# A change to a kernel

A Trainium2 kernel in Tile. Each change is traced through the code before it is run; then its result is given, and at the end why.

## The inputs

From the reference program:

~~~python
D_MODEL = 1024
BATCH = 1
SEQ = 256
DEPTH = 1
CHUNK = 64
Q_BLOCK = 128
MIX_WIDTH = D_MODEL
HG_WIDTH = MIX_WIDTH // 2
HG_HEADS = 4
HG_DK = HG_WIDTH // HG_HEADS
FOX_WIDTH = MIX_WIDTH - HG_WIDTH
FOX_HEADS = 8
FOX_DH = FOX_WIDTH // FOX_HEADS
IN_COLS = 4 * HG_WIDTH + 3 * FOX_WIDTH + FOX_HEADS
N_EXPERT_GROUPS = 4
EXPERTS_PER_GROUP = 4
N_EXPERTS = N_EXPERT_GROUPS * EXPERTS_PER_GROUP
TOP_K = 2
EXPERT_HIDDEN = D_MODEL // 2
NORM_EPS = 1e-6
NEG_INF = -1e30
DEPTH_2 = 2
RMS_EPS = 1e-6
D_FF = 2816
SSD_WIDTH = D_MODEL
SSD_HEADDIM = 64
SSD_HEADS = SSD_WIDTH // SSD_HEADDIM
SSD_GROUPS = 2
SSD_HPG = SSD_HEADS // SSD_GROUPS
SSD_STATE = 128
SSD_CONV = 5
SSD_CHUNK = 128
SSD_XBC = SSD_WIDTH + 2 * SSD_GROUPS * SSD_STATE
MLA_HEADS = 8
MLA_Q_LORA = D_MODEL // 4
MLA_KV_LORA = D_MODEL // 8
MLA_NOPE = 64
MLA_ROPE = 32
MLA_QK = MLA_NOPE + MLA_ROPE
MLA_V = 64
MLA_WIDTH = MLA_HEADS * MLA_V
ROPE_BASE = 10000.0
ATTN_BLOCK = 128
CONV_WIDTH = D_MODEL // 2
CONV_K = 3
def setup_inputs(seed=0):
    out = dict(first_inputs(seed))
    for name, value in second_inputs(seed + 1).items():
        if name != "x":
            out[name + "_2"] = value
    return out
def setup_inputs(seed=0):
    import zlib
    import numpy as np
    out = dict(_drawn_inputs(seed))
    spreads = {}
    factors = {'hg_norm': 2.831,
     'b_expert': 3.204,
     'mla_q_norm_2': 2.732,
     'mla_k_head_norm_2': 2.678,
     'b_group': 3.161}
    for name, (base, spread) in spreads.items():
        noise = np.random.default_rng([zlib.crc32(name.encode()), seed]).standard_normal(out[name].shape)
        drawn = base * np.exp(spread * noise) if base else spread * noise
        out[name] = __import__('jax').numpy.asarray(drawn.astype(out[name].dtype))
    for name, factor in factors.items():
        out[name] = (out[name] * factor).astype(out[name].dtype)
    return out
~~~

## The kernel

This version passes the check below. Parts that the changes do not touch are left out, as marked.

~~~python
import math
from contextlib import ExitStack
import numpy as np
import concourse.bacc as bacc
import concourse.bass as bass
import concourse.tile as tile
from concourse import bass_utils, mybir
F32 = mybir.dt.float32
F32R = mybir.dt.float32r
BF16 = mybir.dt.bfloat16
I32 = mybir.dt.int32
AF = mybir.ActivationFunctionType
# ... lines 13 to 15 left out
P = 128
# ... lines 17 to 20 left out
CH = 2048
# ... lines 22 to 27 left out
NMORE = 4
# ... lines 29 to 44 left out
def _colstacked(parts):
    off, outs, pos = {}, [], 0
    for name, a in parts:
        off[name] = (pos, a.shape[1])
        outs.append(a)
        pos += a.shape[1]
    return off, np.ascontiguousarray(np.concatenate(outs, axis=1))
def layout(inp):
# ... lines 53 to 66 left out
    for nm in ("ffn1", "ffn2"):
        for l in range(2):
            g, u, d = (f[f"{nm}_w_{s}_2"][l] for s in ("gate", "up", "down"))
# ... lines 70 to 72 left out
            for i in range(11):
                for j in (2 * i, 2 * i + 1):
                    ch.append(np.concatenate([gt[j], ut[j]], axis=1))
                ch.append(dn[i])
# ... lines 77 to 93 left out
    cp = [("final", _cols(f["final_norm"])), ("attn_norm", _cols(f["attn_norm"])), ("ffn_norm", _cols(f["ffn_norm"])),
# ... lines 95 to 115 left out
    rp.append(("final", f["final_norm"]))
# ... lines 117 to 120 left out
COL_SIZES = [("final", 8), ("attn_norm", 8), ("ffn_norm", 8), ("lb0", 4), ("lb1", 4), ("hg_norm", 1), ("fox_norm", 1),
# ... lines 122 to 129 left out
ROW_SIZES.append(("final", 1024))
# ... lines 131 to 138 left out
def constants():
# ... lines 140 to 150 left out
          ("inv", np.tile((10000.0 ** (-np.arange(16, dtype=np.float32) / np.float32(16))).astype(np.float32), (P, 1)))]
    c["cf"] = np.concatenate([a for _, a in fc], axis=1).astype(np.float32)
    lev = []
    for L in (1, 2, 4, 8, 16, 32, 64):
        s, t = i[:, None], i[None, :]
        lev.append(((s // (2 * L) == t // (2 * L)) & (s % (2 * L) < L) & (t % (2 * L) >= L)).astype(np.int32))
    c["lev"] = np.concatenate(lev, axis=1).astype(np.int32)
    return c
CF_OFF, CF_N = _offsets([("ident", 128), ("incl", 128), ("excl", 128), ("low", 128), ("lowi", 128),
                           ("esel", 16), ("w4", 4), ("half8", 32), ("iota", 128), ("inv", 16)])
class Weights:
    def __init__(self, sub):
        self.sub, self.hi, self.lo = sub, [], []
    def __call__(self, a, n):
        i, o = divmod(a, self.sub)
        return self.hi[i][:, o:o + n], self.lo[i][:, o:o + n]
class Kern:
    def __init__(self, tc, ctx, io):
        self.tc, self.nc, self.ctx, self.io = tc, tc.nc, ctx, io
        nc = self.nc
        ep = lambda *a, **k: ctx.enter_context(tc.tile_pool(*a, **k))
        self.const = ep(name="const", bufs=1)
        self.res = ep(name="res", bufs=1)
        self.act = ep(name="act", bufs=1)
        self.wp = ep(name="wp", bufs=1)
        self.sm = ep(name="sm", bufs=3)
        self.ps = ep(name="ps", bufs=1, space=PSUM)
        self.X = [self.res.tile([P, D], F32, name=f"X{t}") for t in range(TB)]
        self.cf = self.const.tile([P, CF_N], F32, name="cf")
        self.colt = self.const.tile([P, COL_N], F32, name="colt")
        self.rowt = self.const.tile([P, ROW_N - D], F32, name="rowt")
        with tc.high_priority(offset=100000):
# ... lines 183 to 189 stand in the diff
    def half_X(self, h):
        s = slice(h * 512, (h + 1) * 512)
        for t in range(TB):
            self.nc.sync.dma_start(self.X[t][:, s], self.io["x"][t][:, s])
    def small_inputs(self):
        nc, rows = self.nc, self.io["rows"]
        nc.sync.dma_start(self.colt[:, 24:], self.io["cols"][:, 24:])
        nc.sync.dma_start(self.cf[:, P:], self.io["cf"][:, P:])
        nc.sync.dma_start(self.rowt, bass.AP(tensor=rows.tensor, offset=rows.offset, ap=[[0, P], [1, ROW_N - D]]))
    def cfs(self, n):
        o, s = CF_OFF[n]
        return self.cf[:, o:o + s]
    def col(self, n, i=None):
        o, s = COL_OFF[n]
        return self.colt[:, o:o + s] if i is None else self.colt[:, o + i:o + i + 1]
    def row(self, n):
        o, m = ROW_OFF[n]
        return self.rowt[:, o:o + m]
    def bank(self, tag="wk", bufs=None):
        return self.ps.tile([P, 512], F32, name=tag, tag=tag, bufs=bufs or 4)
    def load(self, ap, n=CH, sub=1024, eng=None):
        nc = self.nc
        w = Weights(sub)
        with self.tc.high_priority(offset=AHEAD):
            if self.ready:
                raw = self.ready.pop(0)
            else:
                raw = self.raw()
                for a in range(0, n, sub if self.fine else n):
                    s = slice(a, a + (sub if self.fine else n))
                    nc.sync.dma_start(raw[:, s], ap[:, s])
            for a in range(0, n, sub):
                hi = self.wp.tile([P, 1024], F32R, name="hi", tag="hi", bufs=5)
                lo = self.wp.tile([P, 1024], F32R, name="lo", tag="lo", bufs=5)
                s = slice(a, a + sub)
                nc.scalar.copy(hi[:, :sub], raw[:, s])
                (eng or nc.vector).tensor_tensor(lo[:, :sub], raw[:, s], hi[:, :sub].bitcast(F32), op=OP.subtract)
                w.hi.append(hi)
                w.lo.append(lo)
        return w
    def mm3(self, out, ah, al, bh, bl, start, stop):
        nc = self.nc
        nc.tensor.matmul(out, ah, bh, start=start, stop=False)
        nc.tensor.matmul(out, ah, bl, start=False, stop=False)
        nc.tensor.matmul(out, al, bh, start=False, stop=stop)
    def rsqrt(self, out, ss, scale, n, pool=True):
        nc = self.nc
        v = self.sm.tile([P, 32], F32, name="rsv")[:, :n]
        nc.vector.tensor_scalar(v, ss, scale, EPS, op0=OP.mult, op1=OP.add)
        if n <= 2 and pool:
            nc.gpsimd.tensor_tensor(out, v, self.nhalf[:, :n], op=OP.pow)
            return
        y = self.sm.tile([P, 32], F32, name="rsy")[:, :n]
        c = self.sm.tile([P, 32], F32, name="rsc")[:, :n]
        self.newton(out, v, y, c)
    def newton(self, out, v, y, c):
        nc = self.nc
        nc.vector.tensor_scalar(c.bitcast(I32), v.bitcast(I32), 1, None, op0=OP.logical_shift_right)
        nc.vector.tensor_scalar(y.bitcast(I32), c.bitcast(I32), -1.0, float(0x5F3759DF), op0=OP.mult, op1=OP.add)
        for i in range(3):
            nc.vector.tensor_tensor(c, y, y, op=OP.mult)
            nc.vector.scalar_tensor_tensor(c, c, -0.5, v, op0=OP.mult, op1=OP.mult)
            nc.vector.scalar_tensor_tensor(out if i == 2 else y, c, 1.5, y, op0=OP.add, op1=OP.mult)
    def urgent(self):
        return self.tc.high_priority(offset=URGENT)
    def add_to_X(self, t, n, ps, scale):
        x = self.X[t][:, n * 512:(n + 1) * 512]
        with self.urgent():
# ... lines 258 to 270 left out
    def half_parts(self, h):
        out = []
        for n in "hl":
            a = self.act.tile([P, 4, T], F32R, name=f"x{n}{h}", tag=f"x{n}{h}")
            out.append([a[:, i] for i in range(4)])
        return out
    def enter(self, h):
        gain = self.gains[0]
        if gain is None:
# ... lines 280 to 284 left out
        hi, lo = self.half_parts(h)
        xh += hi
        xl += lo
        for k, ps in self.half_T(h):
            with self.urgent():
                for j in range(2):
                    g = self.fin[:, k + j:k + j + 1] if gain == "fin" else self.col(gain, k + j)
                    s = slice(j * T, (j + 1) * T)
# ... lines 293 to 295 left out
        if h == 1:
            self.gains.pop(0)
    def inv_rms(self, pool=True):
        nc = self.nc
        ss = self.sm.tile([P, 2, TB], F32, name="ss")
        inv = self.sm.tile([P, TB], F32, name="inv")
        for n in range(2):
            for t in range(TB):
                junk = self.act.tile([P, 512], BF16, name="junk")
                nc.scalar.activation(junk, self.X[t][:, n * 512:(n + 1) * 512], AF.Square, accum_out=ss[:, n, t:t + 1])
        nc.vector.tensor_tensor(ss[:, 0], ss[:, 0], ss[:, 1], op=OP.add)
        self.rsqrt(inv, ss[:, 0], 1.0 / D, TB, pool)
        return inv
    def bcast(self, inv, pool=None):
        nc = self.nc
        ps = self.bank("acc")
        for t in range(TB):
            nc.tensor.matmul(ps[:, t * P:(t + 1) * P], inv[:, t:t + 1].to_broadcast([P, P]), self.ident,
                             start=True, stop=True)
        o = self.act.tile([P, T], F32, name="invb")
        nc.scalar.copy(o, ps[:, :T])
        return o
    def ffn(self, w, final=False):
        with self.tc.tile_pool(name="ffn", bufs=1) as fp:
            self._ffn(fp, self.io[w], final)
    def final_norm(self, fp):
        nc, rows = self.nc, self.io["rows"]
        row = fp.tile([P, D], F32, name="final")
        nc.scalar.dma_start(row, bass.AP(tensor=rows.tensor, offset=rows.offset + ROW_OFF["final"][0],
                                         ap=[[0, P], [1, D]]))
        inv = self.inv_rms()
        for t in range(TB):
            nc.vector.scalar_tensor_tensor(self.X[t], self.X[t], inv[:, t:t + 1], row, op0=OP.mult, op1=OP.mult)
        inv1 = self.inv_rms()
        nc.vector.tensor_tensor(inv, inv, inv1, op=OP.mult)
        return inv
    def _ffn(self, fp, ap, final):
        nc = self.nc
# ... lines 334 to 348 stand in the diff
                                        invb.unsqueeze(1).to_broadcast([P, 2, T]), op=OP.mult)
            else:
                nc.vector.tensor_tensor(gu[:, 0], gate[:, :T], invb, op=OP.mult)
                nc.vector.tensor_tensor(gu[:, 1], up[:, :T], invb, op=OP.mult)
            sg = fp.tile([P, T], F32, name="sg", bufs=2)
            nc.scalar.activation(sg, gu[:, 0], AF.Silu)
            h = fp.tile([P, T], F32, name="h", bufs=2)
            nc.vector.tensor_tensor(h, gu[:, 1], sg, op=OP.mult)
            hh = fp.tile([P, T], F32R, name="hh", bufs=4)
            hl = fp.tile([P, T], F32R, name="hl", bufs=4)
            nc.scalar.copy(hh, h)
            nc.vector.tensor_sub(hl, h, hh.bitcast(F32))
            return hh, hl
        def gate_up(j):
            w = self.load(ap[3 * (j // 2) + j % 2])
# ... lines 364 to 370 stand in the diff
                for t in range(TB):
                    ts = slice(t * P, (t + 1) * P)
                    if i == 10 and n == 1 and t == 1:
                        self.enter(0)
                    for j in range(2):
                        hh, hl = hs[j]
                        self.mm3(acc[t][n], hh[:, ts], hl[:, ts], *w(j * 1024 + n * 512, 512),
# ... lines 378 to 388 stand in the diff
                down(j // 2 - 1, hs[:2], acc)
                hs = hs[2:]
    def block1(self):
        self.n512 = 6
        with self.tc.tile_pool(name="blk1", bufs=1) as mp:
            self._block1(mp)
    def projA(self, w_ap, xh, xl, tag="wk", between=None):
        ps = [self.bank(tag) for _ in range(TB)]
        for c in range(2):
            w = self.load(w_ap[c])
            for k in range(4):
                kk = c * 4 + k
                for t in range(TB):
                    ts = slice(t * P, (t + 1) * P)
                    self.mm3(ps[t], xh[kk][:, ts], xl[kk][:, ts], *w(k * 512, 512), kk == 0, kk == KT - 1)
                if k % 2 and between is not None:
                    between(c * 4 + k)
        return ps
    def _block1(self, mp):
        nc, io = self.nc, self.io
        win, wout = io["win"], io["wout"]
        lev = mp.tile([P, 7 * P], I32, name="lev")
        v = mp.tile([P, TB, 512], F32, name="hv")
        self.enter(0)
        xh, xl = self.xT
# ... lines 414 to 419 left out
        self.fine = True
        ps = self.projA(win[4:6], xh, xl, "acc", between)
        self.fine = False
        with self.tc.high_priority(offset=AHEAD):
            self.small_inputs()
            nc.sync.dma_start(lev, io["lev"])
        self.setup()
        inv = self.inv_rms()
        for t in range(TB):
            nc.scalar.activation(v[:, t], ps[t], AF.Copy, scale=inv[:, t:t + 1])
        invb = self.bcast(inv)
        iv2 = invb.unsqueeze(1).to_broadcast([P, 2, T])
# ... lines 432 to 447 left out
        f = mp.tile([P, 4, T], F32, name="hf", tag="C", bufs=2)
# ... lines 449 to 453 left out
        cum = self.fox_cum(mp, xh, xl, invb)
# ... lines 455 to 478 left out
        logits, turn, values = self.fox_steps(mp, fq, fk, fv, cum, fo)
# ... lines 480 to 487 left out
        turn(0)
        def during_values(k):
            u = k // 2 + 2
            logits(u)
            turn(u - 1)
            if u % 2:
                step()
        def during_gate(k):
            if k == 1:
                turn(5)
# ... lines 498 to 504 left out
        ps = self.projA(win[12:14], xh, xl, "acc", during_values)
# ... lines 506 to 508 left out
        ps = self.projA(win[6:8], xh, xl, "acc", during_gate)
        post = []
        gates = mp.tile([P, TB, 512], F32, name="hg", tag="fq")
        for t in range(TB):
# ... lines 513 to 517 left out
            post.append(g)
        self.slots = [s for h in range(2) for s in zip(*self.half_parts(h))]
# ... lines 520 to 530 left out
        self.head_norm(mp, o, 4, P, post=post)
        acc = [[self.bank("acc") for _ in range(2)] for _ in range(TB)]
        ops = self.head_T(mp, fo, 8, 64, lambda i: self.col("fox_norm"))
        self.out_proj(acc, wout, 2, ops, True, False)
        ops = self.head_T(mp, o, 4, P, lambda i: hgn)
        def tail(n, t):
            self.add_to_X(t, n, acc[t][n], 1.0)
            self.moe_enter(n, t)
        self.out_proj(acc, wout, 0, ops, False, True, tail)
# ... lines 540 to 560 left out
    def hgrn_factors(self, mp, H, li):
# ... lines 562 to 565 left out
        C = mp.tile([P, 4, T], F32, name="C", tag="C", bufs=2)
# ... lines 567 to 574 left out
    def hgrn_scores(self, H, li, C):
        nc = self.nc
        S, SX, lev = H["S"], H["SX"], H["lev"]
        if li == 0:
# ... lines 579 to 581 left out
            nc.scalar.copy(SX.rearrange("p h q -> p (h q)"), ps)
# ... lines 583 to 592 left out
    def fox_cum(self, mp, xh, xl, invb):
# ... lines 594 to 597 left out
        nc.scalar.copy(fh, wf)
        nc.vector.tensor_sub(fl, wf, fh.bitcast(F32))
        ps = self.bank()
        for k in range(KT):
            s = slice(k * 8, (k + 1) * 8)
# ... lines 603 to 606 left out
        nc.vector.tensor_tensor(x, ps[:8, :T], invb[:8], op=OP.mult)
# ... lines 608 to 629 left out
    def fox_steps(self, mp, fq, fk, fv, cum, o):
# ... lines 631 to 637 left out
        def logits(u):
            t, n, hs = heads(u)
# ... lines 640 to 642 left out
            for j, h in enumerate(hs):
# ... lines 644 to 648 left out
            self.softmax(mp, p, ps, len(hs), 1.0)
        def turn(u):
            p = st.pop(("p", u))
            ps = self.bank()
            for i in range(4):
                s = slice(i * P, (i + 1) * P)
# ... lines 655 to 657 left out
        def values(u):
            t, n, hs = heads(u)
            pt = st.pop(("t", u))
            ps = self.bank()
            nb = t + 1
            for j, h in enumerate(hs):
# ... lines 664 to 669 left out
            self.normalise_heads(mp, pair[:, j0:j0 + len(hs), par], ps, len(hs))
        return logits, turn, values
    def more_raw(self, n):
        self.morectx = self.tc.tile_pool(name="more", bufs=1)
        self.more, self.nmore = self.morectx.__enter__(), n
    def fewer_raw(self):
        self.morectx.__exit__(None, None, None)
        self.nmore = 0
    def raw(self, more=None):
        self.turn = (self.turn + 1) % (NRAW + self.nmore)
        if more if more is not None else self.turn < self.nmore:
            return self.more.tile([P, CH], F32, name="more", tag="more", bufs=NMORE)
        return self.wp.tile([P, CH], F32, name="raw", tag="raw", bufs=NRAW)
    def prefetch(self, aps):
        out = []
        for ap in aps:
            out.append(self.raw(True))
            self.nc.sync.dma_start(out[-1], ap)
        return out
    def moe(self):
        with self.tc.tile_pool(name="moe", bufs=1) as mp:
            self._moe(mp)
    def moe_enter(self, n, t):
        nc = self.nc
        if n == 0 and t == 0:
            self.xT = self.raw().rearrange("p (k t) -> p k t", k=KT)
            self.xtok, self.rps = [], []
        if t == 0:
            self.xtok.append([self.act.tile([P, TB, 512], F32R, name=f"xt{p}{n}", tag=f"x{p}{n}") for p in "hl"])
        hi, lo = self.xtok[n]
        x = self.X[t][:, n * 512:(n + 1) * 512]
        last = n == 1 and t == 1
        def turn(n, t):
            ps = self.bank()
            for k in range(4):
                nc.tensor.transpose(ps[:, k * P:(k + 1) * P], self.X[t][:, (4 * n + k) * P:(4 * n + k + 1) * P], self.ident)
            self.evacuate(self.xT[:, 4 * n:4 * n + 4, t * P:(t + 1) * P], ps.rearrange("p (k t) -> p k t", k=4), n == t)
        def route(n, t):
            if n == 0:
                self.rps.append(self.bank())
            for k in range(4 * n, 4 * n + 4):
                nc.tensor.matmul(self.rps[t][:20, :P], self.wr[:, k], self.xT[:, k, t * P:(t + 1) * P],
                                 start=k == 0, stop=k == KT - 1)
        if n == 0 and t == 1:
            turn(0, 0)
        if n == 1 and t == 0:
            turn(0, 1)
            route(0, 0)
            route(0, 1)
        if last:
            turn(1, 0)
            route(1, 0)
            turn(1, 1)
            route(1, 1)
        with self.urgent():
            nc.scalar.copy(hi[:, t], x)
            (nc.gpsimd if last else nc.vector).tensor_tensor(lo[:, t], x, hi[:, t].bitcast(F32), op=OP.subtract)
    def _moe(self, mp):
        nc = self.nc
        with self.urgent():
# ... lines 730 to 736 stand in the diff
            self.moe_pass(mp, R, 1)
        self.ready, self.nmore = ready, NMORE
    def first_max(self, mp, name, p, also=None):
        nc = self.nc
        m = mp.tile([P, TB, 1], F32, name=name + "m")
        nc.vector.tensor_reduce(m[:, :, 0], p, axis=AX.X, op=OP.max)
        sc = mp.tile([P, TB, 4], F32, name=name + "s")
        nc.vector.tensor_tensor(sc, p, m.to_broadcast([P, TB, 4]), op=OP.is_equal)
        nc.vector.tensor_tensor(sc, sc, self.cfs("w4").unsqueeze(1).to_broadcast([P, TB, 4]), op=OP.mult)
        ms = mp.tile([P, TB, 1], F32, name=name + "k")
        nc.vector.tensor_reduce(ms[:, :, 0], sc, axis=AX.X, op=OP.max)
        oh = mp.tile([P, TB, 4], F32, name=name + "o")
        if also is not None:
            nc.vector.tensor_tensor(also, sc, ms.to_broadcast([P, TB, 4]), op=OP.is_equal)
        nc.vector.tensor_tensor(oh, sc, ms.to_broadcast([P, TB, 4]), op=OP.is_equal)
        return m, oh
    def route(self, mp, inv):
        nc = self.nc
        lt = mp.tile([20, T], F32, name="Lt")
        for t in range(TB):
            nc.vector.tensor_copy(lt[:, t * P:(t + 1) * P], self.rps[t][:20, :P])
        ps = self.bank()
        L = mp.tile([P, TB, 20], F32, name="L")
        for t in range(TB):
            nc.tensor.transpose(ps[:, 20 * t:20 * t + 20], lt[:, t * P:(t + 1) * P], self.ident[:20, :20])
# ... lines 762 to 780 left out
    def gates(self, mp, R):
# ... lines 782 to 817 left out
        nc.scalar.copy(gp[:, :, 0], gt)
        nc.vector.tensor_tensor(gp[:, :, 1], gt, gp[:, :, 0].bitcast(F32), op=OP.subtract)
        return gp
    def moe_pass(self, mp, R, p):
        nc, w = self.nc, self.io["wmoe"]
# ... lines 823 to 833 left out
        def gather(k):
            ps = self.bank()
            hi, lo = self.xtok[k // 4]
            s = slice(k % 4 * P, (k % 4 + 1) * P)
            for t in range(TB):
                r = pm[:, t].rearrange("p g s -> p (g s)")
                nc.tensor.matmul(ps, hi[:, t, s], r, start=t == 0, stop=False)
                nc.tensor.matmul(ps, lo[:, t, s], r, start=False, stop=t == 1)
# ... lines 842 to 858 left out
        def place(g, n, y):
            yh = mp.tile([P, 512], F32R, name="yh", bufs=2)
            yl = mp.tile([P, 512], F32R, name="yl", bufs=2)
            with self.urgent():
                nc.scalar.copy(yh, y)
                nc.vector.tensor_sub(yl, y, yh.bitcast(F32))
            def scatter():
                for t in range(TB):
                    ps = self.bank()
                    sl = pt[:, g, t * P:(t + 1) * P]
                    nc.tensor.matmul(ps, sl, yh, start=True, stop=False)
                    nc.tensor.matmul(ps, sl, yl, start=False, stop=True)
                    self.add_to_X(t, n, ps, 1.0)
            return scatter
        def half(i, part):
            sl = slice(i // 4 * P, (i // 4 + 1) * P)
            ps = self.bank("wk" if i or part else "acc")
            for c in range(2):
                wt = self.load(w[6 * i + 2 * part + c], eng=None if i or part else nc.gpsimd)
                for k in range(4):
                    kk = 4 * c + k
                    self.mm3(ps, xgh[:, kk, sl], xgl[:, kk, sl], *wt(k * 512, 512), kk == 0, kk == KT - 1)
                    if i == 0 and part == 0 and kk < KT - 2:
                        gather(kk + 2)
            return ps
        def hidden(i, gate, up):
            g, e = divmod(i, 4)
            sg = mp.tile([P, 512], F32, name="msg", bufs=1)
            h = mp.tile([P, 512], F32, name="mh", bufs=2)
            with self.urgent():
                nc.scalar.activation(sg, gate, AF.Silu, scale=gs[:, g, 4:5])
                nc.vector.scalar_tensor_tensor(h, up, gs[:, g, e:e + 1], sg, op0=OP.mult, op1=OP.mult)
            return h
        def hidden_T(h):
            ps = self.bank()
            for k in range(4):
                nc.tensor.transpose(ps[:, k * P:(k + 1) * P], h[:, k * P:(k + 1) * P], self.ident)
            hh = mp.tile([P, 512], F32R, name="mhh", bufs=2)
            hl = mp.tile([P, 512], F32R, name="mhl", bufs=2)
            with self.urgent():
# ... lines 899 to 905 stand in the diff
                if wt[c] is None:
                    wt[c] = self.load(w[6 * i + 4 + c])
                for k in range(2):
# ... lines 909 to 914 stand in the diff
                for j in range(2):
                    for t in range(TB):
                        nc.tensor.transpose(ps[:, j * T + t * P:j * T + (t + 1) * P], pm[:, t, g + j].bitcast(F32),
                                            self.ident)
                nc.scalar.copy(pt[:, g:g + 2].rearrange("p a t -> p (a t)"), ps)
        h, todo, acc = None, [], None
        for i in range(17):
            gate = half(i, 0) if i < 16 else None
            if i == 0 and p == 0:
                R["gp"] = self.gates(mp, R)
            if i:
                hp = hidden_T(h)
            for f in todo:
                f()
            todo = []
            if i < 16:
                up = half(i, 1)
                if i == 0:
                    slot_gates()
                h = hidden(i, gate, up)
            if i == 1:
                slots_T()
# ... lines 937 to 945 stand in the diff
        nc, c = self.nc, self.const
        self.ones = c.tile([P, 1], F32, name="ones")
        nc.vector.memset(self.ones, 1.0)
        self.esel = c.tile([P, 16], F32R, name="esel")
        nc.vector.tensor_copy(self.esel, self.cfs("esel"))
        self.epair = c.tile([48, 16, 64], F32R, name="epair")
        nc.vector.tensor_copy(self.epair, self.cfs("esel")[:48].unsqueeze(2).to_broadcast([48, 16, 64]))
        self.identb = c.tile([P, P], BF16, name="identb")
        nc.vector.tensor_copy(self.identb, self.ident)
        self.onesb = c.tile([P, P], BF16, name="onesb")
        nc.vector.memset(self.onesb, 1.0)
        self.exclb = c.tile([P, P], BF16, name="exclb")
        nc.vector.tensor_copy(self.exclb, self.cfs("excl"))
        self.fin = c.tile([P, KT], F32, name="fin")
        nc.vector.tensor_tensor(self.fin, self.col("final"), self.col("ffn1_norm0"), op=OP.mult)
        self.wr = c.tile([P, KT, 20], F32, name="wr")
        nc.vector.tensor_tensor(self.wr, self.col("wr").rearrange("p (k e) -> p k e", k=KT),
                                self.col("ffn_norm").unsqueeze(2).to_broadcast([P, KT, 20]), op=OP.mult)
        self.maskb = []
        for nm in ("low", "excl"):
            m = c.tile([P, P], BF16, name=f"mask_{nm}")
            nc.vector.tensor_scalar(m, self.cfs(nm), NEG, None, op0=OP.mult)
            self.maskb.append(m)
        self.rows48 = []
        for i in range(5):
            z = c.tile([P, T], F32R, name=f"rows{i}")
            nc.vector.tensor_scalar(z, self.ones.to_broadcast([P, T]), 0.0, None, op0=OP.mult)
            self.rows48.append(z)
# ... lines 974 to 979 left out
    def rope_tables(self):
        nc, c = self.nc, self.const
        posi = c.tile([P, TB], I32, name="posi")
        nc.scalar.dma_start(posi, self.io["pos"])
# ... lines 984 to 988 left out
            nc.vector.tensor_scalar(ang[:, 1, t], self.cfs("inv"), posf[:, t:t + 1], None, op0=OP.mult)
# ... lines 990 to 1009 left out
    def projB2(self, ap, xh, xl, tag="acc", between=None):
        w = self.load(ap)
        ps = self.bank(tag)
        for j in range(2):
            self.projB(ps[:, j * T:(j + 1) * T], w, j * 1024, xh, xl)
            if between is not None:
                between()
        return ps
    def t256(self, mp, name):
        return mp.tile([P, T], F32, name=name, tag="t256", bufs=6)
    def t512(self, mp, name):
        return mp.tile([P, 512], F32, name=name, tag="t512", bufs=self.n512)
    def mix(self, l):
        self.n512 = 6
        with self.tc.tile_pool(name=f"mix{l}", bufs=1) as mp:
            self._mix(l, mp)
    def _mix(self, l, mp):
        nc, io = self.nc, self.io
        win, wlat, wout = io[f"win2_{l}"], io[f"wlat_{l}"], io[f"wout2_{l}"]
        xh, xl = self.xT
        lat = mp.tile([P, TB, 448], F32, name="lat", tag="lat")
        lps = [self.bank("acc") for _ in range(TB)]
        for c in range(2):
            w = self.load(wlat[c], 4 * 448, 896)
            for k in range(4):
                for t in range(TB):
                    ts = slice(t * P, (t + 1) * P)
# ... lines 1037 to 1040 left out
        inv = self.inv_rms()
        for t in range(TB):
            nc.scalar.activation(lat[:, t], lps[t][:, :448], AF.Copy, scale=inv[:, t:t + 1])
        invb = self.bcast(inv)
        iv2 = invb.unsqueeze(1).to_broadcast([P, 2, T])
        invb2 = mp.tile([P, T], F32, name="invb2")
        nc.scalar.activation(invb2, invb, AF.Square)
# ... lines 1048 to 1061 left out
        cv = dict(y=mp.tile([P, 4, T], F32, name="cvy"), pp=pp, at={}, invb2=invb2, invb=invb, ops=[])
        todo, fill = [], []
        def proj(c):
            ps = self.projB2(win[c], xh, xl, between=lambda: fill.pop(0)() if fill else None)
            while todo:
                todo.pop(0)()
            return ps
        def X(c):
            todo.extend(self.conv5(mp, c, proj(c), xs, cwh, cbh, xp[c % 2], iv2))
        def V(c):
            self.conv3(l, mp, c, proj(6 + c), cv)
        def Z(c):
# ... lines 1074 to 1080 left out
            todo.append(silu)
# ... lines 1082 to 1093 left out
        fill.append(lambda: None)
# ... lines 1095 to 1103 left out
        for i in range(4):
            cv["ops"].append(self.conv_tile(l, mp, cv, i))
        Z(3)
        while fill:
            fill.pop(0)()
        while todo:
            todo.pop(0)()
# ... lines 1111 to 1130 left out
    def conv3(self, l, mp, c, ps, cv):
# ... lines 1132 to 1134 left out
        nc.scalar.copy(sb, ps)
# ... lines 1136 to 1142 left out
                nc.vector.tensor_tensor(pp[:, 1:T + 1], o, cv["at"][i], op=OP.mult)
# ... lines 1144 to 1152 left out
                nc.vector.tensor_tensor(y, o, cv["at"][i], op=OP.mult)
    def conv_rms(self, mp, cv):
        nc = self.nc
        sel = self.cfs("half8").rearrange("p (i a) -> p i a", i=4)
        ps = self.bank()
# ... lines 1158 to 1169 left out
        nc.vector.tensor_tensor(r, r, cv["invb"][:8], op=OP.mult)
        nc.scalar.copy(z[:8], r)
        nc.vector.tensor_tensor(z[32:40], r, z[:8].bitcast(F32), op=OP.subtract)
        cv["row"] = z
    def conv_tile(self, l, mp, cv, i):
# ... lines 1175 to 1181 left out
        hh, hl = self.ring_parts(mp)
        nc.scalar.copy(hh, yn)
        nc.vector.tensor_sub(hl, yn, hh.bitcast(F32))
        return hh, hl
    def parts(self, mp):
        return self.slots.pop(0) if self.slots else self.ring_parts(mp)
    def ring_parts(self, mp):
        return (mp.tile([P, T], F32R, name="oh", tag="oh", bufs=4), mp.tile([P, T], F32R, name="ol", tag="ol", bufs=4))
    def out_tile(self, acc, wt, i, hh, hl, first, last, tail=None):
        for h in range(2):
            for t in range(TB):
                ts = slice(t * P, (t + 1) * P)
                self.mm3(acc[t][h], hh[:, ts], hl[:, ts], *wt(i * 1024 + h * 512, 512), first, last)
                if tail is not None:
                    tail(h, t)
    def out_proj(self, acc, w, c0, ops, first, last, tail=None):
        n = len(ops)
        for j in range(0, n, 2):
            wt = self.load(w[c0 + j // 2])
            if tail is not None and j == n - 2:
                for h in range(2):
                    for t in range(TB):
                        for i in range(2):
                            hh, hl = (a[:, t * P:(t + 1) * P] for a in ops[j + i])
                            self.mm3(acc[t][h], hh, hl, *wt(i * 1024 + h * 512, 512), False, i == 1)
                        tail(h, t)
                return
            for i in range(2):
                self.out_tile(acc, wt, i, *ops[j + i], first and j + i == 0, last and j + i == n - 1)
    def ssd_prepare(self, l, mp, lat):
# ... lines 1212 to 1214 left out
        raw, ab, dt, ld, nd = mk("dtraw"), mk("dtab"), mk("dt"), mk("dtln"), mk("dtna")
        nc.vector.tensor_tensor(raw, lat[:, :, 416:448], dtb.unsqueeze(1).to_broadcast([P, TB, 32]), op=OP.add)
        nc.scalar.activation(ab, raw, AF.Abs)
# ... lines 1218 to 1221 left out
        nc.vector.scalar_tensor_tensor(dt, raw, 0.0, ab, op0=OP.max, op1=OP.add)
# ... lines 1223 to 1226 left out
        for d in range(2):
            rp = self.bank()
            tri = self.cfs(("incl", "lowi")[d])
            hd = slice(16 * d, 16 * d + 16)
# ... lines 1231 to 1235 left out
            tgt.append(self.split_rows(d, 16, rp[:16, :T], -1.0))
            src.append(self.split_rows(2 + d, 16, rp[:16, T:]))
        up = self.bank()
        nc.tensor.matmul(up[:, 0:16], self.cfs("low"), nd[:, 0, 0:16], start=True, stop=True)
        nc.tensor.matmul(up[:, 16:32], self.cfs("excl"), nd[:, 1, 16:32], start=True, stop=True)
        u = mp.tile([P, 32], F32, name="u")
        for d in range(2):
            hd = slice(16 * d, 16 * d + 16)
            nc.vector.scalar_tensor_tensor(u[:, hd], up[:, hd], -1.0, ld[:, d, hd], op0=OP.mult, op1=OP.add)
        nc.scalar.activation(u, u, AF.Exp)
        tx = self.rows48[4]
        for t in range(TB):
            nc.scalar.copy(tx[:48, t * P:(t + 1) * P], tgt[1 - t][:48, t * P:(t + 1) * P])
        return dict(tgt=tgt, src=src, u=u, tx=tx)
    def ssd_operands(self, mp, S, xs):
# ... lines 1251 to 1255 left out
        for g in range(2):
# ... lines 1257 to 1260 left out
            for t in range(TB):
                nc.scalar.copy(cb[:, g, 0, t], ps[:, t * T + t * P:t * T + t * P + P])
                nc.scalar.copy(cb[:, g, 1, t], ps[:, t * T + (1 - t) * P:t * T + (1 - t) * P + P])
            for t in range(TB):
# ... lines 1265 to 1267 left out
                nc.scalar.copy(xt[:, t, 8 * g:8 * g + 8].rearrange("p h q -> p (h q)"), ps)
# ... lines 1269 to 1272 left out
    def ssd_scan(self, l, mp, S, xs, zs, wout, mla, cv):
        nc = self.nc
        xt, xu, cb = S["xt"], S["xu"], S["cb"]
        inv = mp.tile([P, 2, TB], F32, name="ginv")
        ssq = mp.tile([P, 2, T], F32, name="ssq", tag="v65")
        slots = [s for h in range(2) for s in zip(*self.half_parts(h))]
        def decay(i):
            ms = []
            for d in range(2):
# ... lines 1282 to 1290 left out
                for t in range(TB):
                    ts = slice(t * P, (t + 1) * P)
# ... lines 1293 to 1295 left out
                ms.append(m)
# ... lines 1297 to 1302 left out
        def outputs(i, mv):
# ... lines 1304 to 1310 left out
            for d in range(2):
                s = slice(T + (1 - d) * P, T + (2 - d) * P)
                nc.tensor.matmul(yp[:, s], xu[:, d, 2 * i:2 * i + 2].rearrange("p a q -> p (a q)"),
                                 cb[:, g, 1, d], start=True, stop=True)
            for j in range(2):
                for t in range(TB):
                    ts = slice(t * P, (t + 1) * P)
# ... lines 1318 to 1324 left out
            hh, hl = slots[i]
            gn = self.col(f"ssd_norm{l}", i)
            nc.scalar.activation(hh, y, AF.Copy, scale=gn)
            nc.vector.scalar_tensor_tensor(hl, y, gn, hh.bitcast(F32), op0=OP.mult, op1=OP.subtract)
# ... lines 1329 to 1334 left out
            return hh, hl
        def project(i, hh, hl):
            g = i // 4
            if i % 4 == 0:
                S["acc"] = [[self.bank("acc") for _ in range(2)] for _ in range(TB)]
            if i % 2 == 0:
                S["wt"] = self.load(wout[2 + i // 2], eng=nc.gpsimd)
            if i % 4 < 3:
                self.out_tile(S["acc"], S["wt"], i % 2, hh, hl, i % 4 == 0, False)
# ... lines 1344 to 1348 left out
            self.out_tile(S["acc"], S["wt"], 1, hh, hl, False, True,
                          lambda n, t: self.add_to_X(t, n, S["acc"][t][n], inv[:, g, t:t + 1]))
        def project_others(c, ops, n, tag):
            wt = self.load(wout[c + n], eng=nc.gpsimd)
            for t in range(TB):
# ... lines 1354 to 1356 left out
                for i in range(4):
                    hh, hl = (a[:, t * P:(t + 1) * P] for a in ops[i])
                    self.mm3(ps, hh, hl, *wt(i * 512, 512), i == 0, i == 3)
                self.add_to_X(t, n, ps, 1.0)
        mv, ops = {}, {}
        for i in range(10):
            if i < 8:
                mv[i] = decay(i)
            if i < 2:
                project_others(0, cv["ops"], i, "acc")
            if i == 1:
                self.head_norm(mp, mla["o"], 8, 64)
            if 0 <= i - 1 < 8:
                ops[i - 1] = outputs(i - 1, mv.pop(i - 1))
# ... lines 1371 to 1374 left out
            if i >= 2:
                project(i - 2, *ops.pop(i - 2))
# ... lines 1377 to 1389 left out
        inv = mp.tile([P, 2, TB], F32, name="linv")
# ... lines 1391 to 1401 left out
    def mla_project(self, l, mp, M):
        nc, io = self.nc, self.io
# ... lines 1404 to 1406 left out
        for k in range(3):
# ... lines 1408 to 1411 left out
            hh, hl = self.parts(mp)
            nc.scalar.activation(hh, ps[:, :T], AF.Copy, scale=g)
            nc.vector.scalar_tensor_tensor(hl, ps[:, :T], g, hh.bitcast(F32), op0=OP.mult, op1=OP.subtract)
            lt.append((hh, hl))
# ... lines 1416 to 1418 left out
        hs = mp.tile([P, 2, 16], F32, name="hss")
        w = self.load(io[f"wuq_{l}"], 1536, 768)
        for t in range(TB):
            ts = slice(t * P, (t + 1) * P)
            for n in range(2):
# ... lines 1424 to 1430 left out
                nc.vector.tensor_reduce(hs[:, 0, 8 * t + 4 * n:8 * t + 4 * n + 4], sq, axis=AX.X, op=OP.add)
        w = self.load(io[f"wukv_{l}"], 1024)
        for t in range(TB):
            ts = slice(t * P, (t + 1) * P)
            for n in range(2):
# ... lines 1436 to 1440 left out
                nc.scalar.copy(self.v65(v, t)[:, 4 * n:4 * n + 4, 0:64], pv[:, :, 64:128])
                nc.vector.tensor_tensor(k[:, t, 4 * n:4 * n + 4, 0:64], pv[:, :, 0:64],
                                        kh[:, 0:64].unsqueeze(1).to_broadcast([P, 4, 64]), op=OP.mult)
                nc.vector.tensor_reduce(hs[:, 1, 8 * t + 4 * n:8 * t + 4 * n + 4], sq, axis=AX.X, op=OP.add)
# ... lines 1445 to 1448 left out
        M.update(q=q, k=k, v=v, hs=hs, kp=kp)
    def mla_heads(self, l, mp, M):
        nc = self.nc
        q, k, hs, kp, ss = M["q"], M["k"], M["hs"], M["kp"], M["ss"]
        inv = mp.tile([P, 2, 16], F32, name="hinv")
        nc.vector.tensor_tensor(hs[:, 1].rearrange("p (t h) -> p t h", t=TB), hs[:, 1].rearrange("p (t h) -> p t h", t=TB),
                                ss[:, 2].unsqueeze(2).to_broadcast([P, TB, 8]), op=OP.add)
        self.rsqrt(inv.rearrange("p a h -> p (a h)"), hs.rearrange("p a h -> p (a h)"), 1.0 / 96, 32)
# ... lines 1457 to 1463 left out
    def mla_steps(self, mp, M):
# ... lines 1465 to 1488 left out
        def turn(u):
            ps = self.bank()
            for i in range(4):
                s = slice(i * P, (i + 1) * P)
# ... lines 1493 to 1495 left out
        def values(u):
            t, h = u // 4, u % 4 * 2
            pt = st.pop(u)
# ... lines 1499 to 1505 left out
        def step(i):
            for f, u in ((values, i - 4), (turn, i - 2), (logits, i)):
# ... lines 1508 to 1511 left out
    def evacuate(self, out, ps, vector):
        with self.urgent():
            if vector:
                self.nc.vector.tensor_copy(out, ps)
            else:
                self.nc.scalar.copy(out, ps)
    def softmax(self, mp, p, ps, n, scale):
        nc = self.nc
        mx = mp.tile([P, 4], F32, name="mx", tag="mx", bufs=3)[:, :n]
# ... lines 1521 to 1523 left out
        for j in range(n):
            s = slice(j * w, (j + 1) * w)
            nc.scalar.activation(p[:, s], ps[:, s], AF.Exp, scale=scale, bias=mx[:, j:j + 1])
    def normalise_heads(self, mp, o, ps, n):
        nc = self.nc
        pv = ps[:, :n * 96].rearrange("p (h d) -> p h d", h=n)
        rs = mp.tile([P, 4, 1], F32, name="rs", bufs=2)[:, :n]
        nc.vector.reciprocal(rs, pv[:, :, 64:65])
        nc.vector.tensor_tensor(o, pv[:, :, 0:64], rs.to_broadcast([P, n, 64]), op=OP.mult)
    def head_norm(self, mp, o, nh, dh, ts=(0, 1), post=None):
# ... lines 1534 to 1536 left out
        ss = mp.tile([P, 16], F32, name="oss", bufs=2)[:, :n]
        inv = mp.tile([P, 16], F32, name="oinv", bufs=2)[:, :n]
# ... lines 1539 to 1543 left out
        for i, t in enumerate(ts):
            nc.vector.tensor_tensor(o[:, t], o[:, t], inv[:, i * nh:(i + 1) * nh].unsqueeze(2).to_broadcast([P, nh, dh]),
                                    op=OP.mult)
            if post is not None:
                of = o[:, t].rearrange("p h d -> p (h d)")
                nc.vector.tensor_tensor(of, of, post[t], op=OP.mult)
    def head_T(self, mp, o, nh, dh, gain):
# ... lines 1551 to 1553 left out
        for i in range(w // P):
# ... lines 1555 to 1558 left out
            hh, hl = self.parts(mp)
            g = gain(i)
            nc.scalar.activation(hh, ps[:, :T], AF.Copy, scale=g)
            nc.vector.scalar_tensor_tensor(hl, ps[:, :T], g, hh.bitcast(F32), op0=OP.mult, op1=OP.subtract)
            ops.append((hh, hl))
        return ops
    def plan(self, phases):
        self.gains = []
        for ph in phases:
            if ph[0] == "block1":
                self.gains.append("attn_norm")
            elif ph[0] == "mix":
                self.gains.append(f"mix_norm{ph[1]}")
            elif ph[0] == "ffn":
                self.gains.append("fin" if len(ph) > 2 else f"{ph[1][:4]}_norm{ph[1][5]}")
        self.gains.append(None)
    def store(self, out):
        for n in range(2):
            for t in range(TB):
                s = slice(n * 512, (n + 1) * 512)
                self.nc.sync.dma_start(out[t * P:(t + 1) * P, s], self.X[t][:, s])
def body(tc, io, out, phases):
    with ExitStack() as ctx:
        k = Kern(tc, ctx, io)
# ... lines 1583 to 1586 left out
PHASES = [("more_raw", NMORE), ("block1",), ("moe",), ("ffn", "ffn1_0", True), ("fewer_raw",),
          ("rope_tables",), ("mix", 0), ("ffn", "ffn2_0"), ("ffn", "ffn1_1"), ("mix", 1), ("ffn", "ffn2_1")]
def build(arrs, phases=PHASES):
    nc = bacc.Bacc("TRN2", target_bir_lowering=False, num_devices=1)
    io = {n: nc.dram_tensor(f"in_{n}_dram", a.shape, mybir.dt.from_np(a.dtype), kind="ExternalInput").ap()
          for n, a in arrs.items()}
    out = nc.dram_tensor("out_0_dram", (T, D), F32, kind="ExternalOutput").ap()
    with tile.TileContext(nc) as tc:
        body(tc, io, out, phases)
# ... lines 1596 to 1601 left out
~~~

## The check

Each version is built for the chip and then run in the instruction-level simulator with its race detector on. The run must end, and the outputs must be finite and agree with the reference within bounds. A version can fail by a data race, a semaphore race, a deadlock, NaN or inf, wrong values, a read of memory that it has not written, or a refusal by the build. The simulator fills memory that was never written with NaN and refuses most reads of bytes that still belong to an earlier tile. Tile gives a tile its slot at its first write; tiles of one tag take their slots in the order in which the code first writes them, while other ready work may be reordered; a deadlock over slots is found when the kernel is built.

## Change 1, to the kernel above

~~~diff
--- before.py
+++ after.py
@@ -183,7 +183,7 @@
             self.half_X(0)
             nc.scalar.dma_start(self.cf[:, :P], io["cf"][:, :P])
             nc.scalar.dma_start(self.colt[:, :24], io["cols"][:, :24])
-        self.turn, self.nmore, self.ready, self.slots, self.fine = 0, 0, [], [], False
+        self.turn, self.nmore, self.ready, self.slots, self.fine, self.first = 0, 0, [], [], False, None
         self.ident = self.cfs("ident")
         self.nhalf = self.const.tile([P, 2], F32, name="nhalf")
         nc.gpsimd.memset(self.nhalf, -0.5)
@@ -334,15 +334,15 @@
         if final:
             self.enter(0)
         xh, xl = self.xT
-        w = self.load(ap[0])
+        w, self.first = self.first or self.load(ap[0]), None
         first = [self.bank("acc") for _ in range(2)]
         for part in range(2):
             self.projB(first[part][:, :T], w, part * 1024, xh, xl, 0, 4)
         self.enter(1)
         for part in range(2):
             self.projB(first[part][:, :T], w, part * 1024, xh, xl, 4, 8)
-        invb = self.bcast(self.final_norm(fp) if final else self.inv_rms())
-        def hidden(gate, up):
+        inv = self.final_norm(fp) if final else self.inv_rms()
+        def hidden(gate, up=None):
             gu = fp.tile([P, 2, T], F32, name="gu", bufs=2)
             if up is None:
                 nc.vector.tensor_tensor(gu, gate.rearrange("p (a t) -> p a t", a=2),
@@ -364,7 +364,7 @@
             ps = self.bank()
             for part in range(2):
                 self.projB(ps[:, part * T:(part + 1) * T], w, part * 1024, xh, xl)
-            return hidden(ps, None)
+            return ps
         def down(i, hs, acc):
             w = self.load(ap[3 * i + 2])
             for n in range(2):
@@ -378,11 +378,13 @@
                                  i == 0 and j == 0, i == 10 and j == 1)
                     if i == 10:
                         self.add_to_X(t, n, acc[t][n], 0.5)
-        hs = [hidden(*first)]
+        ps = gate_up(1)
+        invb = self.bcast(inv)
+        hs = [hidden(*first), hidden(ps)]
         acc = None
-        for j in range(1, 23):
+        for j in range(2, 23):
             if j < 22:
-                hs.append(gate_up(j))
+                hs.append(hidden(gate_up(j)))
             if j % 2 == 0:
                 if acc is None:
                     acc = [[self.bank("acc") for _ in range(2)] for _ in range(TB)]
@@ -730,7 +732,10 @@
             inv = self.inv_rms(False)
             R = self.route(mp, inv)
         self.moe_pass(mp, R, 0)
-        ready = self.prefetch([self.io["ffn1_0"][i] for i in (0, 1, 3, 2)])
+        ap = self.io["ffn1_0"]
+        ready = self.prefetch([ap[i] for i in (0, 1, 3, 2)])
+        self.ready = [ready.pop(0)]
+        self.first = self.load(ap[0])
         n = nc.values_load(R["big"][0:1, 0:1], min_val=0, max_val=T)
         self.nmore = 0
         with self.tc.If(n > P):
@@ -899,7 +904,7 @@
                 nc.scalar.copy(hh, ps)
                 nc.vector.tensor_sub(hl, ps, hh.bitcast(F32))
             return hh, hl
-        def down(i, hh, hl, acc):
+        def down(i, hh, hl, acc, after=None):
             e = i % 4
             wt = [None, None]
             for n, c in ((0, 0), (0, 1), (1, 0), (1, 1)) if i == 15 else ((0, 0), (1, 0), (0, 1), (1, 1)):
@@ -909,6 +914,8 @@
                     ks = slice((2 * c + k) * P, (2 * c + k + 1) * P)
                     self.mm3(acc[n], hh[:, ks], hl[:, ks], *wt[c](k * 1024 + n * 512, 512),
                              e == 0 and c == 0 and k == 0, e == 3 and c == 1 and k == 1)
+                if after is not None and (n, c) == (0, 1):
+                    after()
         def slots_T():
             for g in range(0, 4, 2):
                 ps = self.bank()
@@ -937,9 +944,13 @@
             if i:
                 if i % 4 == 1:
                     acc = [self.bank("acc") for _ in range(2)]
-                down(i - 1, *hp, acc)
-                if i % 4 == 0:
-                    todo = [place((i - 1) // 4, n, acc[n]) for n in range(2)]
+                if i < 16:
+                    down(i - 1, *hp, acc)
+                    if i % 4 == 0:
+                        todo = [place(i // 4 - 1, n, acc[n]) for n in range(2)]
+                else:
+                    down(15, *hp, acc, lambda: todo.append(place(3, 0, acc[0])))
+                    todo.append(place(3, 1, acc[1]))
         for f in todo:
             f()
     def setup(self):
~~~

### Trace

1. The hunks in order.
 - `__init__`: adds `self.first = None`.
 - `_ffn` head: weight 0 comes from `self.first or self.load(ap[0])`. `bcast` leaves this place and `inv` (pool sm, 3 buffers) is kept. `hidden` gets the default `up=None`.
 - `gate_up`: returns its "wk" bank instead of `hidden`'s pair.
 - `_ffn` loop: `gate_up(1)` is issued before `bcast(inv)`, and the loop starts at 2.
 - `_moe`: one of the four prefetched "more" tiles is split at once into 2 "hi" and 2 "lo" tiles, held over `tc.If(n > P)`.
 - `down`: gets a callback `after` at `(n, c) == (0, 1)`.
 - `moe_pass` tail: at i = 16, `place(3, 0, ...)` is called inside `down`, and `place(3, 1, ...)` after it.

2. `w, self.first = self.first or self.load(ap[0]), None`. `Weights` defines `__init__` and `__call__` only, so an instance is true. The right side is evaluated before `self.first` is cleared. The phases run ("moe",) and then ("ffn", "ffn1_0", True), so the held object is `ffn1_0[0]`, the one that call wants. Later ffn calls find None and load for themselves. Closed.

3. Do the remaining ready tiles match their consumers? `prefetch` fills weights 0, 1, 3, 2. `self.ready = [ready.pop(0)]` leaves the local list at 1, 3, 2. `self.load(ap[0])` pops the only entry, so pass 1 sees an empty `self.ready` and uses ordinary raw tiles with `nmore = 0`. After the If, `self.ready, self.nmore = ready, NMORE` installs 1, 3, 2. In `_ffn`, `gate_up(1)` asks for `ap[3*0+1]` = 1, `gate_up(2)` for `ap[3]`, `down(0)` for `ap[2]`. That is 1, 3, 2. Was something in `self.ready` overwritten? Every load in pass 0 pops until the list is empty, and `self.ready` only gains entries by assignments in `_moe` or in lines left out; pass 0 makes nearly a hundred loads, far more than the prefetched tiles.

4. The held weights and the "hi" ring. Each tag has `bufs=5`; `self.first` holds 2 of each until `_ffn`'s `projB` calls, which lie after the If. Pass 1 therefore has 3 hi and 3 lo slots. Tile takes slots from a free pool, so the two held ones need not be the next in a rotation.
 - `half`: c = 0 takes 2 slots, c = 1's first part the third. k = 0, 1 use part 0 and k = 2, 3 use part 1, in load order, so part 0 frees early. No block.
 - `down` for i < 15: order (0,0), (1,0), (0,1), (1,1). Weight c = 0 is finished before c = 1 is used. No block with 3.

5. `down(15, ...)`: order (0,0), (0,1), (1,0), (1,1). wt[0] occupies 2 slots and is used again at (1,0); wt[1] part 0 takes the last one, and wt[1] part 1 has none. In strict code order the matmul (0,1) k = 1 needs wt[1] part 1, whose slot is freed only by (1,0) k = 0, which stands after it. Is that a cycle?
 The matmuls at (1,0) read `hh`, `hl` and wt[0], and write `acc[1]`, a different tile from `acc[0]`. They have no dependency on the (0,1) matmuls. The part 1 copy cannot be placed for lack of a slot, so (0,1) k = 1 is not ready; the scheduler may take other ready work, and (1,0) k = 0 is ready. It completes the accessors of wt[0] part 0, frees a hi and a lo slot, and part 1 is then written. The next first write of the tag is still wt[1] part 1, so code order of first writes is kept. The same reasoning covers "lo". For these matmuls of `down(15)` the order matters only for first writes and true dependencies, so no cycle remains among them. The PE stream is emitted in the scheduled order, so the running queue does not block either.

6. Could the first write of `self.first`'s tiles fall after the If? In code they precede every hi of pass 1 and follow every hi of pass 0, so they are placed before the block. The pass 0 slots free up as its last matmuls go. At i = 16 of pass 0, wt[0] and wt[1] take 4 slots, leaving one for an early part of `first`; the second waits for a release of wt[0]. No reverse dependence of wt on `first` exists. Whether the If runs or not, the bytes of `first` are written outside it.

7. The raw side: the split reads the first "more" tile, which its `dma_start` writes; Tile tracks that. The "more" pool has NMORE = 4 buffers for four prefetches, and `nmore = 0` in the If stops further use. After it, freeing slot 0 earlier only adds room.

8. `after` in `down`. It stands inside the n, c loop, after the k loop. At i = 15, e = 3; on (0,1) the last matmul has stop for c = 1, k = 1. `acc[0]` has then received (0,0) and (0,1), all of its work. `place(3, 0, acc[0])` reads it by `nc.scalar.copy(yh, y)` and the subtract, ordered by tile dependencies behind the matmuls even where step 5 reorders. PE then writes `acc[1]`, another bank, since every bank tile is 2 KiB; ACT or DVE on `acc[0]` beside that is no collision. The lambda's `acc` is the list made at i = 13, not replaced after it.
 Indices: i = 4, 8, 12 give `place(0..2)`, equal to the old `(i-1)//4`. At i = 16 `todo` was reset to [], then gets n = 0 and n = 1, and both run in the final loop. "yh", "yl" have 2 buffers, and the scatters of group 2 are issued before, in the `for f in todo` of i = 13. Closed.

9. `_ffn`: `gate_up(1)` uses `xh`, `xl` after both `enter` calls, so all 8 k tiles are issued. Its "wk" bank is held until `hidden(ps)`. Between them only `bcast` takes a bank, under "acc", where two `first` banks leave two free. Then `hidden(*first)` frees the two, and `acc` at j = 2 takes four once the `invb` copy has finished. The "wk" banks of `gate_up(2)` do not depend on the `acc` ones. No cycle.

10. Names: `invb` is a closure variable of `hidden`, assigned before the first call; `gate_up` no longer reads it. `hidden(ps)` takes the `up is None` path, as `hidden(ps, None)` did. `inv` is written by `inv_rms` or `final_norm`; between that and `bcast` nothing allocates tag "inv". In `final_norm` only two of three buffers are taken. The matmul in `bcast` still takes `inv` as F32 from SBUF, legal for TensorE, which the Trainium skill gives as a reader of SBUF writing only to PSUM.

11. Loop counts: hs starts with hidden 0 and 1. j = 2 appends 2, `down(0)` takes 0 and 1, leaving one. j = 21 appends the last, j = 22 appends none and `down(10)` takes the final two. "hh", "hl" have 4 buffers and at most three pairs plus the next are live, as before.

12. Weighing. No wrong index, missing writer or new bank sharing turned up. The riskiest place is pass 1 with only three free hi and lo slots at `down(15)`, where strict order would lock; it closes because the (1,0) matmuls into `acc[1]` depend on nothing from (0,1). The forecast is a pass, with a slot deadlock at the build as the remaining risk.

Verdict before the run: it passes the check (chance of passing: 77 in 100).

### Result

The version deadlocked.

~~~text
DeadlockException: Deadlock detected!
Tile hi_4349 (needed by I-4322, BassTileConditionalBlock from kernel.py::741) is waiting for a slot of tag 'hi' (without tag= or offset=, a tile's tag is its name) of pool 'wp' (bufs=5); only 2 of that tag's slots are held (by hi_4300, hi_4304), but this control-flow block can't start until as many are free as its body uses.
Tile more_7249 (needed by I-7250, InstDMACopy from kernel.py::220) is waiting for a slot of tag 'more' (without tag= or offset=, a tile's tag is its name) of pool 'more' (bufs=4); all of that tag's slots are held by more_4294, more_4296, more_4298, more_7180.
If the tiles on a line above must be live at the same time, raise bufs= for their tag or give some of them another tag.
  line 1610, in kernel: nc = build(arrs)
  line 1605, in build: with tile.TileContext(nc) as tc:
~~~

## Trying a fix

The message says that the conditional block, I-4322, wants slots of tag "hi" while hi_4300 and hi_4304 hold two of five. In `moe_pass`, `self.load` cycles through more than five "hi" tiles, so the body of `tc.If(n > P)` asks for all five free before it starts. The two holders match the halves of `self.first = self.load(ap[0])`, written before the block and last read by `projB` in `_ffn`, after it. Neither can go first; step 4 counted three slots as enough. "lo" is held alike. The more_7249 line follows from it: the three remaining prefetches are also read only after the block. That load set the fault off. A repair can hold the split weight in slots that the body never uses: tag "more", since `nmore = 0` there. No extra SBUF is needed.

~~~diff
--- before.py
+++ after.py
@@ -208,5 +208,5 @@
     def bank(self, tag="wk", bufs=None):
         return self.ps.tile([P, 512], F32, name=tag, tag=tag, bufs=bufs or 4)
-    def load(self, ap, n=CH, sub=1024, eng=None):
+    def load(self, ap, n=CH, sub=1024, eng=None, held=False):
         nc = self.nc
         w = Weights(sub)
@@ -219,7 +219,12 @@
                     s = slice(a, a + (sub if self.fine else n))
                     nc.sync.dma_start(raw[:, s], ap[:, s])
+            if held:
+                pair = [self.more.tile([P, CH], F32R, name="more", tag="more", bufs=NMORE) for _ in range(2)]
             for a in range(0, n, sub):
-                hi = self.wp.tile([P, 1024], F32R, name="hi", tag="hi", bufs=5)
-                lo = self.wp.tile([P, 1024], F32R, name="lo", tag="lo", bufs=5)
+                if held:
+                    hi, lo = pair[0][:, a:a + sub], pair[1][:, a:a + sub]
+                else:
+                    hi = self.wp.tile([P, 1024], F32R, name="hi", tag="hi", bufs=5)
+                    lo = self.wp.tile([P, 1024], F32R, name="lo", tag="lo", bufs=5)
                 s = slice(a, a + sub)
                 nc.scalar.copy(hi[:, :sub], raw[:, s])
@@ -734,7 +739,7 @@
         self.moe_pass(mp, R, 0)
         ap = self.io["ffn1_0"]
-        ready = self.prefetch([ap[i] for i in (0, 1, 3, 2)])
-        self.ready = [ready.pop(0)]
-        self.first = self.load(ap[0])
+        self.ready = self.prefetch([ap[0]])
+        self.first = self.load(ap[0], held=True)
+        ready = self.prefetch([ap[i] for i in (1, 3)])
         n = nc.values_load(R["big"][0:1, 0:1], min_val=0, max_val=T)
         self.nmore = 0
~~~

All five "hi" and "lo" slots are free for the block. "more" takes raw 0, its high and low parts and weight 1; weight 3 takes raw 0's slot after the split, so four slots suffice. Weight 2 is no longer prefetched: `down(0)` loads it after weights 1 and 3, in consuming order. New risks are F32R tiles sharing an F32 tag of equal byte size and a fault the deadlock hid. A pass is likely. Chance of passing: 84 in 100.

The patched version passed the check.

The run confirms that the deadlock is gone once the split halves of weight 0 sit in "more"; the patched version was not run on a chip. The patch cures the fault for the check: no "hi" or "lo" tile is held across the block. Given up is the prefetch of weight 2 before the block; `down(0)` now loads it. The edits were tested together, so none is proven alone.

## Why change 1 failed

The deciding rule is in the message: a control-flow block "can't start until as many are free as its body uses". Holding tiles of a tag that the body itself does not use across `tc.If(n > P)` is thus safe only where the held slots and the body's slots fit into `bufs` together. Before the change, `_ffn` split weight 0 into "hi" and "lo" tiles after the block; the tiles held over it were the prefetched raw ones in "more", a tag that the body does not draw on.

On a chip. The build stops while the instructions are being ordered, so no program exists and nothing reaches a chip.

The trace in hindsight. Step 4 went wrong at "No block with 3." It saw the two tiles held over the If and counted the three free slots rightly, then treated the conditional's body as ordinary code whose tiles take slots one at a time, and never asked what the block needs in order to start. The code's side of it was printed: `bufs=5` for each tag, and `moe_pass(mp, R, 1)` inside the `tc.If`, whose loads write far more than five tiles in turn; the rule about the start came only with the message.

Step 5's reordering inside pass 1 is therefore beside the point, since the block never starts. Step 6 asked whether the first writes precede the block, not when the tiles are released. Step 7 was right that nothing in the body draws on "more", and the patched version rests on that. Step 12 named `down(15)` as the tight place; it is the block's entry.

To carry over. When a change keeps tiles of a tag alive across a `tc.If` whose body does not itself use them, add the held slots to the slots that the body uses of that tag (never more than `bufs`, however many tiles it writes in turn) and compare the sum with `bufs`; slots that come free later inside the body do not help it start.
